# A change to a kernel

A Trainium2 kernel in raw Bass. Each change is traced through the code before it is run; then its result is given, and at the end why.

## The inputs

From the reference program:

~~~python
D_MODEL = 1024
BATCH = 1
SEQ = 512
DEPTH = 2
DEC_BATCH = 8
DEC_SEQ = 1
PAST_LEN = 4096
PAGE_SIZE = 128
N_A_LAYERS = DEPTH // 2
N_B_LAYERS = DEPTH - N_A_LAYERS
N_DENSE = (DEPTH + 1) // 2
N_MOE = DEPTH // 2
DN_HEADS = 6
DN_DK = 128
DN_DV = 128
DN_QK_DIM = DN_HEADS * DN_DK
DN_V_DIM = DN_HEADS * DN_DV
CONV_W = 4
CONV_DIM = 2 * DN_QK_DIM + DN_V_DIM
CHUNK = 64
MLA_HEADS = 6
Q_LORA = 384
KV_LORA = 256
QK_NOPE = 128
QK_ROPE = 64
V_HEAD = 128
ROPE_THETA = 10000.0
Q_BLOCK = 128
MLA_SCALE = (QK_NOPE + QK_ROPE) ** -0.5
N_MEM = 256
MEM_HEADS = 4
MEM_HD = 64
MEM_DIM = MEM_HEADS * MEM_HD
MIX_WIDTH = DN_V_DIM + MEM_DIM
IN_A = CONV_DIM + DN_V_DIM + 2 * DN_HEADS + MEM_DIM
IN_B = Q_LORA + MEM_DIM
D_FF = 2816
N_EXPERTS = 8
TOP_K = 2
D_FF_E = 1408
EPS = 1e-6
kernel_name = "yoco_gdn_mla_memory_decoder_step"
F32 = jnp.float32
~~~

The reference program's inputs, by name, type and shape:

~~~text
x_prompt: float32 [1, 512, 1024]
x_sample: float32 [8, 1, 1024]
cache_mem_k: float32 [2, 8, 256, 4, 64]
cache_mem_v: float32 [2, 8, 256, 4, 64]
cache_ckv: float32 [320, 128, 256]
cache_kpe: float32 [320, 128, 64]
state_delta: float32 [1, 8, 6, 128, 128]
state_conv: float32 [1, 8, 3, 2304]
page_table: int32 [8, 32]
mem_prompt: float32 [1, 256, 1024]
g_mix: float32 [2, 1024]
g_ffn: float32 [2, 1024]
g_final: float32 [1024]
w_in_a: float32 [1, 1024, 3340]
conv_w: float32 [1, 4, 2304]
a_log: float32 [1, 6]
dt_bias: float32 [1, 6]
g_onorm: float32 [1, 128]
w_in_b: float32 [1, 1024, 640]
g_qlora: float32 [1, 384]
w_q_b: float32 [1, 384, 1152]
g_kv: float32 [1024]
w_kv_a: float32 [1024, 320]
g_ckv: float32 [256]
w_uk: float32 [256, 6, 128]
w_uv: float32 [256, 6, 128]
g_mem: float32 [2, 1024]
w_mem_kv: float32 [2, 1024, 512]
w_out: float32 [2, 1024, 1024]
w_gate: float32 [1, 1024, 2816]
w_up: float32 [1, 1024, 2816]
w_down: float32 [1, 2816, 1024]
w_router: float32 [1, 1024, 8]
we_gate: float32 [1, 8, 1024, 1408]
we_up: float32 [1, 8, 1024, 1408]
we_down: float32 [1, 8, 1408, 1024]
~~~

## The kernel

This version passes the check below. Parts that the changes do not touch are left out, as marked.

~~~python
from contextlib import ExitStack
import concourse.bass as bass
from concourse import mybir
F32 = mybir.dt.float32
F32R = mybir.dt.float32r
U8 = mybir.dt.uint8
I32 = mybir.dt.int32
ALU = mybir.AluOpType
ACT = mybir.ActivationFunctionType
X = mybir.AxisListType.X
P = 128
D = 1024
KT = D // P
S = 512
NB = 8
T = S + NB
HALF = T // 2
HALVES = [(0, HALF), (HALF, T)]
NT = S // P
H = 6
HD = 128
CW = 4
QKV = 3 * H
CONV = QKV * HD
IN_A = CONV + H * HD + 2 * H + 256
MEM = 256
MH = 4
MD = 64
QL = 384
KV = 256
ROPE = 64
QH = HD + ROPE
QHP = KV + ROPE
FE = 1408
FB = FE // P
DENSE_PARTS = 2
NE = 8
PAGES = 32
GP = 8
NG = PAGES // GP
PAIRS = NB * PAGES // 2
SP_PAIRS = PAGES // 2
PSLOTS = 8
AHEAD = 2
LAG = 6
WS = 11
DS = 4
DENSE_WS = 8
GU_HIGH, D_HIGH = WS - DENSE_WS, 2
DENSE_USES = [len(range(s, 2 * FB, DENSE_WS)) for s in range(WS)]
DENSE_USES[DENSE_WS:] = [0] * GU_HIGH
BLOCKS = 2 * FB + KT
SPLIT_AHEAD = 2
EXPERT_USES = [6, 5, 6, 5, 4, 4, 6, 6]
EPS = 1e-6
MLA_SCALE = QH ** -0.5
MEM_SCALE = MD ** -0.5
UW = 3 + S + NB * CW
CONVW = UW - 3
LEVELS = 7
SEL = 2 * H
NORM_MIX0, NORM_FFN0, NORM_KV, NORM_MIX1, NORM_FFN1, NORM_FINAL = range(6)
GAIN = {NORM_MIX0: 0, NORM_MIX1: 1, NORM_FFN0: 2, NORM_FFN1: 3, NORM_FINAL: 4, NORM_KV: 5}
GAIN_MEM = 6
SLOTS = 176
ROWS = SLOTS // 2
PASSES = (2 * T + NE * (SLOTS - 1)) // SLOTS
ZROWS = -(-(PASSES + 1) * SLOTS // P)
ZFILL = 4
ZCOLS = 256
NGAIN = 8
NEG = -1e30
def build(nc, a, o):
    (y_prompt, y_sample, p_delta, p_conv, p_ckv, p_kpe, p_mem_k, p_mem_v, s_delta, s_conv, s_ckv, s_kpe) = o
    with ExitStack() as ctx:
        def sb(name, shape, dt=F32):
            return ctx.enter_context(nc.sbuf_tensor(name, shape, dt))[:]
        base = {}
        def fixed(name, shape, dt=F32):
            t = sb(name, shape, dt)
            base[name] = nc.sbuf_base - t.free_size() * 4
            return t
        def rounded(name, shape, over, at=0):
            return nc.alloc_sbuf_tensor_at(name, [P] + list(shape), F32R, offset=base[over] + at)[:]
        def sem(name):
            return ctx.enter_context(nc.semaphore(name))
        slots = nc.dram_tensor("slots", (ZROWS * P, D), F32).ap()
# ... lines 88 to 92 left out
        CF = sb("CF", [P, 5 * P + NE + PASSES + 1])
        order = CF[:, 5 * P:5 * P + NE]
        numbers = CF[:, 5 * P + NE:-1]
        run = CF[:, 5 * P + NE + PASSES:]
        ident, ones, incl, cmask, rotT = (CF[:, i * P:(i + 1) * P] for i in range(5))
        sel = sb("sel", [SEL, SEL, P])
        gains = sb("gains", [P, KT, NGAIN])
        convw = sb("convw", [P, QKV, 28])
        cnew = sb("cnew", [P, QKV, 11])
        g_on = sb("g_on", [P, 1])
        g_ql = sb("g_ql", [P, 3])
# ... lines 104 to 107 left out
        dtb = sb("dtb", [P, H])
        epst = sb("epst", [P, 2])
        wba = sb("wba", [P, KT, 2 * H])
        wrt = sb("wrt", [P, KT, NE])
# ... lines 112 to 118 left out
        def bit(*shape):
            n = 1
            for k in shape:
                n *= k
            v = small[:, taken[0]:taken[0] + n]
            taken[0] += n
            if len(shape) == 2:
                v = v.rearrange("p (a b) -> p a b", a=shape[0])
            if len(shape) == 3:
                v = v.rearrange("p (a b c) -> p a b c", a=shape[0], b=shape[1])
            return v
# ... lines 130 to 157 left out
        BGT = rstd[0:2 * H, :]
        arena_bytes = 102960
        arena = fixed("arena", [P, arena_bytes // 4])
        def place(at, *shape):
            n = 1
            for s in shape:
                n *= s
            assert at % 4 == 0 and at + 4 * n <= arena_bytes, (at, shape)
            v = arena[:, at // 4:at // 4 + n]
            if len(shape) == 2:
                v = v.rearrange("p (a b) -> p a b", a=shape[0])
            if len(shape) == 3:
                v = v.rearrange("p (a b c) -> p a b c", a=shape[0], b=shape[1])
            return v, at + 4 * n
        xtok, q = place(0, 5, D)
        gtok, q = place(q, D)
        cvtok, q = place(q, CONV)
        mtok, q = place(q, 2, D)
        mnT, q = place(q, 2, KT, MEM)
        mscr, q = place(q, D)
        kvT, q = place(q, 2, 4, MEM)
        mkt, q = place(q, 2, 2, MEM)
        qkv, q = place(0, QKV, T)
        zs, q = place(q, H, T)
        mq0, q = place(q, 2, T)
        gdn0 = q
        U, q = place(q, 2, UW + 1)
        Y, q = place(q, 2, CONVW)
        Einv, q = place(gdn0, 3, S)
        nWT, q = place(q, 3, S)
        QKT, q = place(q, 3, S)
        LT, q = place(q, 3, S)
        Dinv, q = place(q, 3, S)
        Xs, q = place(q, 3, S)
        cout, _ = place(q, 2, 512)
        EG, q = place(q, S)
        DT, q = place(q, S)
        t1, _ = place(q, S)
        kbg, q = place(q, S)
        vn, q = place(q, 3, P)
        St, q = place(q, 3, P)
        lmw, q = place(q, 2 * LEVELS * P // 4)
        lmask = lmw.bitcast(U8).rearrange("p (l j) -> p l j", l=2 * LEVELS)
        sqb, q = place(gdn0, 2, T)
        nrb, q = place(q, 2, T)
        Ssb, q = place(q, 2, NB * P)
        ktok, q = place(q, H * P)
        kmask, q = place(q, NB, P)
        D_RING = arena_bytes // 32 * 32 - DS * FB * P * 4
        d_ring, q = place(D_RING, DS, FB * P)
        def placed(name, q, *shape):
            _, end = place(q, *shape)
            return rounded(name, shape, "arena", q), end
# ... lines 211 to 262 left out
        def mem_space(at):
            Pm, q = place(at, 2, NT, MEM)
            PTm, q = place(q, 2, 2, S)
            Kb, q = place(q, 2, 2, MEM)
            prod, q = place(q, 2, MEM)
            Vb, q = place(q, NB, 2, MEM)
            return Pm, PTm, Kb, prod, Vb
        mem_bufs = [mem_space(gdn0), mem_space(mla0)]
        mqs = [mq0, mq1]
        bank = [ctx.enter_context(nc.psum_tensor(f"bank{i}", [P, 512], F32))[:, :] for i in range(8)]
# ... lines 273 to 298 left out
        qkv_ready = sem("qkv_ready")
# ... lines 300 to 306 left out
        l2_sq = sem("l2_sq")
        l2_done = sem("l2_done")
# ... lines 309 to 367 left out
        mem_out = sem("mem_out")
# ... lines 369 to 373 left out
        def page_slot(G):
            k = G % PSLOTS
            if k < NG:
                v = page_slots[:, k, :]
            elif k < PSLOTS - 1:
                v = more_slots[:, k - NG, :]
            else:
                v = w_ring[:, 5:8].rearrange("p s k c -> p (s k c)")
            return v[:, 0:GP * KV].rearrange("p (g c) -> p g c", g=GP), v[:, GP * KV:GP * QHP]
# ... lines 383 to 391 left out
        def claim(pe, key, signal=None, pinned=None):
            b = turn[0] % lanes[0] if pinned is None else pinned
            turn[0] += pinned is None
            n = uses[b]
            uses[b] += 1
            if n:
                pe.wait_ge(bank_free[b], n)
            if signal is None:
                fulls[b] += 1
                signal = bank_full[b], fulls[b]
            result[key] = (b, n) + signal
            return bank[b]
        def full(key):
            return bank_full[result[key][0]]
        def free(key):
            return bank_free[result[key][0]]
        def filled(eng, key):
            b, _, s, v = result[key]
            eng.wait_ge(s, v)
            return bank[b]
        def bank_of(key):
            return bank[result[key][0]]
        def freed(eng, key):
            b, n, _, _ = result[key]
            eng.wait_ge(bank_free[b], n + 1)
        def weights_block(pe, key, rhs, spans):
            s = w_turn[0] % WS
            w_turn[0] += 1
            n = w_uses[s]
            w_uses[s] += 1
            w_order.append((key, s, n))
            pe.wait_ge(w_loaded[s], 16 * (n + 1))
            out = [claim(pe, (key, i), (w_used[s], n + 1)) for i in range(len(spans))]
            for kt in range(KT):
                for i, (lo, hi) in enumerate(spans):
                    mm = pe.matmul(out[i][:, 0:hi - lo], w_ring[:, s, kt, :], rhs[:, kt, lo:hi],
                                   start=(kt == 0), stop=(kt == KT - 1))
            mm.then_inc(w_used[s], 1)
        def block_parts(m):
            if m < 2 * FB:
                return w_ring[:, m % DENSE_WS], w_low[:, m % DENSE_WS], gu_high[:, m % GU_HIGH]
            i = m - 2 * FB
            return d_ring[:, i % DS], d_low[:, i % DS], d_high[:, i % D_HIGH]
        def block_used(eng, e, m, back=0):
            f0, w0, d0 = loops["dense"]
            if m < 2 * FB:
                s = m % DENSE_WS
                eng.wait_ge(w_used[s], e * DENSE_USES[s] + w0[s] + m // DENSE_WS + 1 - back * DENSE_USES[s])
            else:
                i = m - 2 * FB
                eng.wait_ge(d_used[i % DS], e * 2 + d0[i % DS] + i // DS + 1 - back * 2)
        def last_in(ring, m):
            first, total = (0, 2 * FB) if m < 2 * FB else (2 * FB, KT)
            i = m - first
            return (m - ring, 0) if i >= ring else (first + max(x for x in range(total) if x % ring == i % ring), 1)
        block = ctx.enter_context(nc.Block())
        @block.tensor
        def _(pe):
            def norm_sum(i, nth, ktiles=KT, src=None):
                src = hT if src is None else src
                pe.wait_ge(sq_done, nth)
                for hf, (lo, hi) in enumerate(HALVES):
                    b = claim(pe, ("ssq", i, hf))
                    for kt in range(ktiles):
                        mm = pe.matmul(b[:, 0:HALF], ones, src[:, kt, lo:hi], start=(kt == 0), stop=(kt == ktiles - 1))
                    mm.then_inc(full(("ssq", i, hf)), 1)
# ... lines 458 to 475 left out
            b = claim(pe, "convw")
            for j in range(QKV):
                mm = pe.transpose(b[:, j * 28:(j + 1) * 28], cvtok[0:28, j * P:(j + 1) * P], ident[0:28, 0:28])
            mm.then_inc(full("convw"), 1)
# ... lines 480 to 499 left out
            norm_sum(NORM_MIX0, KT)
            pe.wait_ge(h_ready, KT)
            pe.wait_ge(small_in, 112)
            b = claim(pe, "ba")
            for t in range(NT + 1):
                n = P if t < NT else NB
                for kt in range(KT):
                    mm = pe.matmul(b[0:n, t * SEL:(t + 1) * SEL], hT[:, kt, t * P:t * P + n], wba[:, kt, :],
                                   start=(kt == 0), stop=(kt == KT - 1))
            mm.then_inc(full("ba"), 1)
            for blk in range(QKV + H + 2):
                weights_block(pe, ("a", blk), hT, HALVES)
                if blk == 2:
                    pe.wait_ge(g_ready, 1)
                    b = claim(pe, "gcum")
                    pe.matmul(b[:, 0:NT * H], incl, gg[:, 0:NT, :], start=True, stop=True).then_inc(full("gcum"), 1)
                if blk == 4:
                    pe.wait_ge(bg_ready, 1)
                    b = claim(pe, "bgT")
                    for c in range(NT):
                        mm = pe.transpose(b[0:SEL, c * P:(c + 1) * P], BG[:, c, :], ident)
                    mm.then_inc(full("bgT"), 1)
                    b = claim(pe, "bgTs")
                    pe.transpose(b[0:SEL, 0:NB], BG[0:NB, NT, :], ident[0:NB, 0:NB]).then_inc(full("bgTs"), 1)
                if blk == 6:
                    freed(pe, "bgT")
                    freed(pe, "bgTs")
                    b = claim(pe, "bgs")
                    for r in range(SEL):
                        mm = pe.matmul(b[:, r * NB:(r + 1) * NB], sel[:, r, :], BGT[:, S:T], start=True, stop=True)
                    mm.then_inc(full("bgs"), 1)
            pe.wait_ge(cnew_ready, QKV)
            for g in range(5):
                n = min(4, QKV - 4 * g)
                b = claim(pe, ("cn", g))
                for j in range(n):
                    mm = pe.transpose(b[0:11, j * P:(j + 1) * P], cnew[:, 4 * g + j, :], ident)
                mm.then_inc(full(("cn", g)), 1)
            for blk in range(2 * H):
                pe.wait_ge(l2_sq, blk + 1)
                for hf, (lo, hi) in enumerate(HALVES):
                    b = claim(pe, ("l2", blk, hf))
                    pe.matmul(b[:, 0:HALF], ones, sqb[:, blk % 2, lo:hi], start=True, stop=True)\
                      .then_inc(full(("l2", blk, hf)), 1)
            pe.wait_ge(l2_done, 2 * H)
            for grp in range(2):
                heads = [3 * grp + i for i in range(3)]
                for h in heads:
                    b = claim(pe, ("row_b", h))
                    pe.matmul(b, sel[:, h, :], BGT[:, 0:S], start=True, stop=True).then_inc(full(("row_b", h)), 1)
                    b = claim(pe, ("row_g", h))
                    pe.matmul(b, sel[:, H + h, :], BGT[:, 0:S], start=True, stop=True).then_inc(full(("row_g", h)), 1)
                    b = claim(pe, ("kk", h))
                    for c in range(NT):
                        k = qkv[:, H + h, c * P:(c + 1) * P]
                        mm = pe.matmul(b[:, c * P:(c + 1) * P], k, k, start=True, stop=True)
                    mm.then_inc(full(("kk", h)), 1)
                    b = claim(pe, ("qk", h))
                    for c in range(NT):
                        mm = pe.matmul(b[:, c * P:(c + 1) * P], qkv[:, H + h, c * P:(c + 1) * P],
                                       qkv[:, h, c * P:(c + 1) * P], start=True, stop=True)
                    mm.then_inc(full(("qk", h)), 1)
                for lv in range(LEVELS):
# ... lines 563 to 588 left out
                for i, h in enumerate(heads):
                    b = claim(pe, ("kt", h))
                    for c in range(NT):
                        mm = pe.transpose(b[:, c * P:(c + 1) * P], qkv[:, H + h, c * P:(c + 1) * P], ident)
                    mm.then_inc(full(("kt", h)), 1)
                    b = claim(pe, ("vt", h))
# ... lines 595 to 635 left out
            b = claim(pe, "qkd")
            pe.matmul(b[:, 0:H * NB], ones, qkp, start=True, stop=True).then_inc(full("qkd"), 1)
            for h in range(H):
                pe.wait_ge(states_in[h % 2], 16 * (h // 2 + 1))
# ... lines 640 to 664 left out
                def scores(m):
                    r = slice((m % 2) * MD, (m % 2) * MD + MD)
                    for j in range(2):
                        b = claim(pe, ("ms", l, m, j))
                        for i in range(2):
                            t = 2 * j + i
                            mm = pe.matmul(b[:, i * MEM:(i + 1) * MEM], mq[r, m // 2, t * P:(t + 1) * P],
                                           memkT[r, l, m // 2, :], start=True, stop=True)
                        mm.then_inc(full(("ms", l, m, j)), 1)
# ... lines 674 to 720 left out
            def mixer_out(l):
                for blk in range(KT):
                    weights_block(pe, ("o", l, blk), hT, HALVES)
            def product(outs, w_low, w_high, x_lows, x_highs, first, last):
                for out, x in zip(outs, x_highs):
                    pe.matmul(out, w_high, x, start=first, stop=False)
                for out, x in zip(outs, x_lows):
                    pe.matmul(out, w_high, x, start=False, stop=False)
                for out, x in zip(outs, x_highs):
                    mm = pe.matmul(out, w_low, x, start=False, stop=last)
                return mm
# ... lines 732 to 787 left out
            for hf, (lo, hi) in enumerate(HALVES):
                b = claim(pe, ("kper", hf))
                pe.matmul(b[:, 0:HALF], rotT, raw[:, 2, lo:hi], start=True, stop=True).then_inc(full(("kper", hf)), 1)
            norm_sum("ql", 3 * KT + 5, 3, sq1)
            pe.wait_ge(kv_ready, 1)
# ... lines 793 to 808 left out
            for j in range(3):
# ... lines 810 to 815 left out
                for hf, (lo, hi) in enumerate(HALVES):
                    freed(pe, ("qp", j, hf))
                    b = claim(pe, ("qpr", j, hf))
                    pe.matmul(b[:, 0:HALF], rotT, sq1[:, j, lo:hi], start=True, stop=True).then_inc(full(("qpr", j, hf)), 1)
            pe.wait_ge(wkv_in, 32)
            pe.wait_ge(qp_ready, 3)
# ... lines 822 to 833 left out
            def attention_scores(h):
                freed(pe, ("kn", h))
                r = slice((h % 2) * ROPE, (h % 2) * ROPE + ROPE)
                for t in range(NT):
                    n = (t + 1) * P
                    b = claim(pe, ("as", h, t))
                    pe.matmul(b[:, 0:n], qn[:, h, t * P:n], knT[:, h, 0:n], start=True, stop=False)
                    pe.matmul(b[:, 0:n], qp[r, h // 2, t * P:n], kpeT[r, 0:n], start=False, stop=True)\
                      .then_inc(full(("as", h, t)), 1)
# ... lines 843 to 879 left out
            for ct in range(2):
                pe.matmul(b[:, 0:NB * H], ones, ownp[:, ct, :], start=(ct == 0), stop=False)
            pe.matmul(b[:, 0:NB * H], ones[0:ROPE, :], ownp[0:ROPE, 2, :], start=False, stop=True).then_inc(full("own"), 1)
            def turn_pair(k):
                G, j = divmod(k, GP // 2)
# ... lines 885 to 896 left out
            def summed_values(n):
                freed(pe, ("pv", n))
                b = claim(pe, ("pvT", n))
                for ct in range(2):
                    mm = pe.transpose(b[:, ct * H:(ct + 1) * H], pvs[0:H, ct * P:(ct + 1) * P], ident[0:H, 0:H])
                mm.then_inc(full(("pvT", n)), 1)
# ... lines 903 to 907 left out
            for k in range(PAIRS + SP_PAIRS + LAG):
# ... lines 909 to 915 left out
                if 0 <= before < NB and at == 3:
                    pe.wait_ge(pdiag_ready, before + 1)
                    b = claim(pe, ("pmB", before))
                    pe.matmul(b[:, 0:H], ones[0:H, :], pdiag[0:H, :], start=True, stop=True).then_inc(full(("pmB", before)), 1)
                v = k - SP_PAIRS - LAG
                if 0 <= v:
# ... lines 922 to 927 left out
                def value_product(i, ct):
                    if v >= 0:
                        mm = pe.matmul(pv[0:H, ct * P:(ct + 1) * P], Pp2[:, sample % 2, (2 * vpair + i) * H:(2 * vpair + i + 1) * H],
                                       values[:, 2 * vj + i, ct * P:(ct + 1) * P], start=(vpair == 0 and i == 0 and ct == 0),
                                       stop=(vpair == SP_PAIRS - 1 and i == 1), skip_group_check=True)
                        if i and ct and vj == GP // 2 - 1:
                            mm.then_inc(groups_used, 1)
# ... lines 935 to 952 left out
                if v >= 0:
                    n, pair = sample, vpair
                    if pair == 1:
                        pe.wait_ge(psum_ready, n + 1)
                        b = claim(pe, ("ptot", n))
                        pe.matmul(b[:, 0:H], ones, psums, start=True, stop=True).then_inc(full(("ptot", n)), 1)
                    if pair == 2 and n:
                        summed_values(n - 1)
# ... lines 961 to 1000 left out
            def expert_tokens(g, b):
                for j in range(2):
                    for r in range(2):
                        mm = pe.transpose(b[:, j * SLOTS + r * ROWS:j * SLOTS + (r + 1) * ROWS],
                                          hrow[0:ROWS, r, (2 * g + j) * P:(2 * g + j + 1) * P], ident[0:ROWS, 0:ROWS])
                mm.then_inc(hx, 1)
# ... lines 1007 to 1035 left out
                    def results(i):
                        bk = 6 + i % 2
                        pe.wait_ge(bank_free[4 + i % 2], p * 4 + f0[4 + i % 2] + i // 2 + 1)
                        pe.wait_ge(bank_free[bk], p * per[bk] + f0[bk] + 2 + i // 2)
                        for r in range(2):
                            mm = pe.transpose(bank[bk][0:ROWS, r * P:(r + 1) * P], yTe[:, i, r * ROWS:(r + 1) * ROWS], ident)
                        mm.then_inc(yx, 1)
# ... lines 1043 to 1055 left out
        def _(dve):
            steps = [0]
            def link(ins):
                steps[0] += 1
                ins.then_inc(dve_step, 1)
                dve.wait_ge(dve_step, steps[0])
            def norm(i, g, nth, new=True):
                if new:
                    freed(dve, ("ssq", i, 1))
                    link(dve.reciprocal(rstd, rstd))
                for kt in range(KT):
                    dve.scalar_tensor_tensor(out=hT[:, kt, :], in0=xT[:, kt, :], scalar=gains[:, kt, GAIN[g]:GAIN[g] + 1],
                                             in1=rstd, op0=ALU.mult, op1=ALU.mult).then_inc(h_ready, 1)
# ... lines 1069 to 1085 left out
            dve.wait_ge(page_rows_ready, 1)
            link(dve.tensor_scalar(page_f, page_f, float(P // GP), run, ALU.mult, ALU.add))
            dve.tensor_copy(page_rows, page_f).then_inc(page_rows_ready, 1)
            b = filled(dve, "convw")
            dve.tensor_copy(convw.rearrange("p a b -> p (a b)"), b[:, 0:QKV * 28]).then_inc(free("convw"), 1)
            for kt in range(KT):
                b = filled(dve, ("xT", kt))
# ... lines 1093 to 1098 left out
            def gate_inputs():
                b = filled(dve, "ba")
                dve.wait_ge(zeros, 3)
                dve.tensor_copy(GB[:, 0:NT, :], b[:, 0:NT * SEL].rearrange("p (a b) -> p a b", a=NT))
                link(dve.tensor_copy(GB[0:NB, NT, :], b[0:NB, NT * SEL:(NT + 1) * SEL]))
                dve.engine_nop().then_inc(free("ba"), 1)
                dve.wait_ge(small_in, 112)
                link(dve.tensor_tensor(A1, GB[:, :, H:SEL], dtb.unsqueeze(1).to_broadcast([P, 5, H]), ALU.add))
                dve.scalar_tensor_tensor(out=AB, in0=A1, scalar=-1.0, in1=A1, op0=ALU.mult, op1=ALU.max).then_inc(gate_in, 1)
            def gate_values():
                dve.wait_ge(gate_ex, 4)
                link(dve.scalar_tensor_tensor(out=A1, in0=A1, scalar=0.0, in1=E1, op0=ALU.max, op1=ALU.add))
                link(dve.tensor_scalar(EB, EB, 1.0, None, ALU.add))
                dve.scalar_tensor_tensor(out=gg, in0=A1, scalar=-1.0, in1=EA.unsqueeze(1).to_broadcast([P, 5, H]),
                                         op0=ALU.mult, op1=ALU.mult).then_inc(g_ready, 1)
                dve.wait_ge(g_ready, 1)
                link(dve.reciprocal(BG[:, :, 0:H], EB))
                link(dve.tensor_copy(BG[0:NB, NT, H:SEL], gg[0:NB, NT, :]))
            def gate_sums():
                b = filled(dve, "gcum")
                dve.tensor_copy(BG[:, 0:NT, H:SEL], b[:, 0:NT * H].rearrange("p (a b) -> p a b", a=NT)).then_inc(free("gcum"), 1)
                freed(dve, "gcum")
                dve.engine_nop().then_inc(bg_ready, 1)
            def gate_rows():
                filled(dve, "bgT")
                dve.tensor_copy(BGT[:, 0:S], bank_of("bgT")[0:SEL, :]).then_inc(free("bgT"), 1)
                filled(dve, "bgTs")
                dve.tensor_copy(BGT[:, S:T], bank_of("bgTs")[0:SEL, 0:NB]).then_inc(free("bgTs"), 1)
                dve.wait_ge(egc_ready, 1)
                link(dve.tensor_tensor(begc, BG[:, 0:NT, 0:H], egc, ALU.mult))
            gate_inputs()
            for blk in range(QKV):
                u, y = U[:, blk % 2, :], Y[:, blk % 2, :]
                freed(dve, (("a", blk), 1))
                freed(dve, (("a", blk), 0))
                dve.wait_ge(upad, 2 + blk + 1)
                if blk >= 2:
                    dve.wait_ge(qkv_ready, 2 * (blk - 1))
                for j in range(CW):
                    tap = convw[:, blk, 24 + j:25 + j]
                    if j == 0:
                        dve.tensor_scalar(y, u[:, 0:CONVW], tap, None, ALU.mult).then_inc(conv_y, 1)
                    else:
                        dve.wait_ge(conv_y, CW * blk + j)
                        dve.scalar_tensor_tensor(out=y, in0=u[:, j:j + CONVW], scalar=tap, in1=y, op0=ALU.mult,
                                                 op1=ALU.add).then_inc(conv_y, 1)
                if blk == 0:
                    gate_values()
                if blk == 3:
                    gate_sums()
                if blk == 5:
                    gate_rows()
            for blk in range(2 * H):
                freed(dve, ("l2", blk, 1))
                link(dve.reciprocal(nrb[:, blk % 2, :], nrb[:, blk % 2, :]))
                dve.tensor_tensor(qkv[:, blk, :], qkv[:, blk, :], nrb[:, blk % 2, :], ALU.mult).then_inc(l2_done, 1)
            dve.wait_ge(l2_done, 2 * H)
            dve.tensor_tensor(qkp, qkv[:, 0:H, S:T], qkv[:, H:2 * H, S:T], ALU.mult).then_inc(qk_prod, 1)
            bc4 = [P, NT, P]
            dve.wait_ge(mem_out, 128)
            for grp in range(2):
                heads = [3 * grp + i for i in range(3)]
                for i, h in enumerate(heads):
                    dve.wait_ge(eg_ready, h + 1)
                    b = filled(dve, ("row_g", h))
                    for c in range(NT):
                        dve.tensor_scalar(DT[:, c * P:(c + 1) * P], b[:, c * P:(c + 1) * P], BG[:, c, H + h:H + h + 1], 0.0,
                                          ALU.subtract, ALU.min)
# ... lines 1167 to 1186 left out
                        def pick(key, dst, m):
                            b = filled(dve, key)
                            dve.copy_predicated(out=dst.rearrange("p (c i) -> p c i", c=NT),
                                                mask=lmask[:, m, :].unsqueeze(1).to_broadcast(bc4),
                                                data=b.rearrange("p (c i) -> p c i", c=NT)).then_inc(free(key), 1)
# ... lines 1192 to 1289 left out
            def add_to_stream(key, blk, hf):
                b = filled(dve, key)
                lo, hi = HALVES[hf]
                dve.tensor_tensor(xT[:, blk, lo:hi], xT[:, blk, lo:hi], b[:, 0:HALF], ALU.add).then_inc(free(key), 1)
            def dense_mixer(name, parts):
                f0, w0, d0 = loops[name]
                per = [8] * 4 + [7] * 4
                with dve.Fori(0, parts) as e:
                    def low_part(m):
                        raw_block, low, top = block_parts(m)
                        dve.wait_ge(high, e * BLOCKS + m + 1)
                        dve.tensor_tensor(low, raw_block, top.bitcast(F32), ALU.subtract).then_inc(split, 1)
# ... lines 1302 to 1345 left out
            def rotate(dst, src, keys, signal):
                for hf, (lo, hi) in enumerate(HALVES):
                    b = filled(dve, keys[hf])
                    dve.tensor_tensor(rot[:, lo:hi], b[:, 0:HALF], cs[:, 1, lo:hi], ALU.mult).then_inc(free(keys[hf]), 1)
                link(dve.tensor_tensor(dst, src, cs[:, 0, :], ALU.mult))
                freed(dve, keys[1])
                freed(dve, keys[0])
                dve.tensor_tensor(dst, dst, rot, ALU.add).then_inc(signal, 1)
# ... lines 1354 to 1404 left out
            def turned(k):
                if k % 2 == 0:
                    b = filled(dve, ("ckt", k))
                    dve.tensor_copy(ckT[:, k % (AHEAD + 1), :], b).then_inc(free(("ckt", k)), 1)
# ... lines 1409 to 1466 left out
            def over(v):
                return v.unsqueeze(2).to_broadcast([P, 5, NE])
# ... lines 1469 to 1542 left out
            for t in range(NT + 1):
                n = P if t < NT else NB
                y1 = back[0:n, 2 * t, :]
                dve.wait_ge(rooted, t + 1)
                link(dve.reciprocal(outss[0:n, t:t + 1], outss[0:n, t:t + 1]))
                dve.scalar_tensor_tensor(out=y1, in0=y1, scalar=outss[0:n, t:t + 1], in1=gfin[0:n, :],
                                         op0=ALU.mult, op1=ALU.mult).then_inc(normed, 1)
        @block.scalar
        def _(act):
            steps = [0]
            def link(ins):
                steps[0] += 1
                ins.then_inc(act_step, 1)
                act.wait_ge(act_step, steps[0])
            def copy(key, dst, src=None, func=ACT.Copy, scale=1.0):
                b = filled(act, key)
                act.activation(dst, b[:, 0:dst.free_size()] if src is None else src(b), func, scale=scale).then_inc(free(key), 1)
            def squares(ready):
                for kt in range(KT):
                    ready(kt)
                    act.activation(hT[:, kt, :], xT[:, kt, :], ACT.Square).then_inc(sq_done, 1)
            def rms(i, n):
                for hf, (lo, hi) in enumerate(HALVES):
                    b = filled(act, ("ssq", i, hf))
                    act.activation(rstd[:, lo:hi], b[:, 0:HALF], ACT.Sqrt, bias=epst[:, 0:1], scale=1.0 / n)\
                       .then_inc(free(("ssq", i, hf)), 1)
            act.wait_ge(mem_in, 32)
            for t in range(2):
                act.activation(mscr, mtok[:, t, :], ACT.Square, accum_out=memss[:, t:t + 1]).then_inc(mem_sq, 1)
                act.wait_ge(mem_sq, t + 1)
            act.wait_ge(zeros, 3)
            act.activation(memss, memss, ACT.Sqrt, bias=epst[:, 0:1], scale=1.0 / D).then_inc(mem_sq, 1)
            freed(act, "xTs")
            squares(lambda kt: None)
            for l in range(2):
                for blk in range(4):
                    copy((("kv", l, blk), 0), memkT[:, l, blk, :] if blk < 2 else kvT[:, l, blk, :])
                for t in range(2):
                    b = filled(act, ("mtok", l, t))
                    act.activation(mkt[:, l, t, :], b[:, 0:MEM], ACT.Copy)
                    act.activation(memv[:, l, t, :], b[:, MEM:2 * MEM], ACT.Copy).then_inc(free(("mtok", l, t)), 1)
            rms(NORM_MIX0, D)
            def silu(blk):
                act.wait_ge(conv_y, CW * (blk + 1))
                y = Y[:, blk % 2, :]
                act.activation(qkv[:, blk, 0:S], y[:, 0:S], ACT.Silu).then_inc(qkv_ready, 1)
                act.activation(qkv[:, blk, S:T], y[:, S + 3::CW], ACT.Silu).then_inc(qkv_ready, 1)
            for blk in range(QKV + H + 2):
                keys = [(("a", blk), hf) for hf in range(2)]
                if blk < QKV:
                    u = U[:, blk % 2, :]
                    if blk >= 2:
                        act.wait_ge(conv_y, CW * (blk - 1))
                        act.wait_ge(cnew_ready, blk - 1)
                    copy(keys[0], u[:, 3:3 + HALF])
                    b = filled(act, keys[1])
                    act.activation(u[:, 3 + HALF:3 + S], b[:, 0:S - HALF], ACT.Copy)
                    act.activation(u[:, S + 6:UW:CW], b[:, S - HALF:HALF], ACT.Copy).then_inc(free(keys[1]), 1)
                elif blk < QKV + H:
                    for hf, (lo, hi) in enumerate(HALVES):
                        copy(keys[hf], zs[:, blk - QKV, lo:hi], func=ACT.Silu)
                else:
                    for hf, (lo, hi) in enumerate(HALVES):
                        copy(keys[hf], mq0[:, blk - QKV - H, lo:hi])
                if blk == 0:
                    act.wait_ge(gate_in, 1)
                    act.activation(E1, AB, ACT.Exp, scale=-1.0).then_inc(gate_ex, 1)
                    act.wait_ge(gate_ex, 1)
                    act.activation(E1, E1, ACT.Ln, bias=ones[:, 0:1]).then_inc(gate_ex, 1)
                    act.activation(EB, GB[:, :, 0:H], ACT.Exp, scale=-1.0).then_inc(gate_ex, 1)
                    act.activation(EA, alog, ACT.Exp).then_inc(gate_ex, 1)
                if 1 <= blk <= QKV:
                    silu(blk - 1)
                if blk == 5:
                    act.wait_ge(bg_ready, 1)
                    act.activation(egc, BG[:, 0:NT, H:SEL], ACT.Exp).then_inc(egc_ready, 1)
                if blk == 7:
                    b = filled(act, "bgs")
                    act.activation(bsamp.rearrange("p a b -> p (a b)"), b[:, 0:SEL * NB], ACT.Copy)
                    act.activation(egs.rearrange("p a b -> p (a b)"), b[:, H * NB:SEL * NB], ACT.Exp).then_inc(free("bgs"), 1)
            for g in range(5):
                n = min(4, QKV - 4 * g) * P
                if g >= 2:
                    act.wait_ge(co_out[g % 2], 32 * (g // 2))
                b = filled(act, ("cn", g))
                act.activation(cout[0:11, g % 2, 0:n], b[0:11, 0:n], ACT.Copy).then_inc(free(("cn", g)), 1)
            def l2_root(blk):
                q = blk < H
                if blk >= 2:
                    act.wait_ge(l2_done, blk - 1)
                for hf, (lo, hi) in enumerate(HALVES):
                    b = filled(act, ("l2", blk, hf))
                    act.activation(nrb[:, blk % 2, lo:hi], b[:, 0:HALF], ACT.Sqrt, bias=epst[:, 1:2] if q else epst[:, 0:1],
                                   scale=float(HD) if q else 1.0).then_inc(free(("l2", blk, hf)), 1)
            act.wait_ge(conv_y, CW * QKV)
            act.wait_ge(cnew_ready, QKV)
            act.wait_ge(qkv_ready, 2 * QKV)
            for blk in range(2 * H):
                if blk >= 2:
                    filled(act, ("l2", blk - 2, 1))
                act.activation(sqb[:, blk % 2, :], qkv[:, blk, :], ACT.Square).then_inc(l2_sq, 1)
                if blk:
                    l2_root(blk - 1)
            l2_root(2 * H - 1)
            for grp in range(2):
                heads = [3 * grp + i for i in range(3)]
                for i, h in enumerate(heads):
                    b = filled(act, ("row_g", h))
                    if h == 0:
                        act.wait_ge(co_out[0], 96)
                        act.wait_ge(co_out[1], 64)
                    else:
                        act.wait_ge(qg_ready, h)
                        act.wait_ge(glx_ready, h)
                    act.activation(EG, b, ACT.Exp).then_inc(eg_ready, 1)
                    freed(act, ("row_g", h))
# ... lines 1659 to 1663 left out
                for i, h in enumerate(heads):
                    b = filled(act, ("vt", h))
                    for c in range(NT):
                        cc = slice(c * P, (c + 1) * P)
                        ins = act.activation(qkv[:, 2 * H + h, cc], b[:, cc], ACT.Copy, scale=BG[:, c, h:h + 1])
                    ins.then_inc(free(("vt", h)), 1)
                    copy(("wT", h), nWT[:, i, :], scale=-1.0)
                for c in range(NT):
                    for i, h in enumerate(heads):
# ... lines 1673 to 1679 left out
            def head_root(h):
                if h >= 2:
                    act.wait_ge(on_done, h - 1)
                for hf, (lo, hi) in enumerate(HALVES):
                    b = filled(act, ("on", h, hf))
                    act.activation(nrb[:, h % 2, lo:hi], b[:, 0:HALF], ACT.Sqrt, bias=epst[:, 0:1], scale=1.0 / HD)\
                       .then_inc(free(("on", h, hf)), 1)
            for h in range(H):
                freed(act, ("outer", h, 1))
                if h >= 2:
                    filled(act, ("on", h - 2, 1))
                act.activation(sqb[:, h % 2, :], hT[:, h, :], ACT.Square).then_inc(on_sq, 1)
                if h:
                    head_root(h - 1)
# ... lines 1694 to 1696 left out
                def exps(m):
                    for j in range(2):
                        act.wait_ge(ms_max, 8 * l + 2 * m + j + 1)
                        if m >= 2:
                            filled(act, ("mpt", l, m - 2, 1))
                        b = filled(act, ("ms", l, m, j))
                        for i in range(2):
                            ins = act.activation(Pm[:, m % 2, 2 * j + i, :], b[:, i * MEM:(i + 1) * MEM], ACT.Exp,
                                                 bias=mmax[:, m, j, i:i + 1], scale=MEM_SCALE, accum_out=msum[:, m, j, i:i + 1])
                        ins.then_inc(free(("ms", l, m, j)), 1)
# ... lines 1707 to 1721 left out
            def dense_mixer(name, parts):
                f0, w0, d0 = loops[name]
                per = [8] * 4 + [7] * 4
                with act.Fori(0, parts) as e:
                    def high_part(m):
                        raw_block, _, top = block_parts(m)
                        if m < 2 * FB:
                            s = m % DENSE_WS
                            act.wait_ge(w_loaded[s], e * 16 * DENSE_USES[s] + 16 * (w0[s] + m // DENSE_WS + 1))
                        else:
                            i = m - 2 * FB
                            act.wait_ge(d_loaded[i % DS], e * 32 + 16 * (d0[i % DS] + i // DS))
                        last, back = last_in(GU_HIGH if m < 2 * FB else D_HIGH, m)
                        block_used(act, e, last, back)
                        act.activation(top, raw_block, ACT.Copy).then_inc(high, 1)
                    for m in range(SPLIT_AHEAD):
                        high_part(m)
                    for m in range(BLOCKS):
                        if m + SPLIT_AHEAD < BLOCKS:
                            high_part(m + SPLIT_AHEAD)
                        if m < 2 * FB and m % 2 == 0:
# ... lines 1743 to 1745 left out
                            for hf, (lo, hi) in enumerate(HALVES):
                                j = 4 * f + hf
                                act.activation(sg[:, f % 2, lo:hi], bank[j % 8][:, 0:HALF], ACT.Silu).then_inc(bank_free[j % 8], 1)
            act.wait_ge(on_done, H)
            act.wait_ge(sd_out[0], 16 * H // 2)
# ... lines 1751 to 1767 left out
            for j in range(2):
                act.activation(sq1[:, j, :], raw[:, j, :], ACT.Square).then_inc(sq_done, 1)
            for blk in range(5):
                for hf, (lo, hi) in enumerate(HALVES):
# ... lines 1772 to 1775 left out
            for j in range(3):
                act.activation(sq1[:, j, :], qlr[:, j, :], ACT.Square).then_inc(sq_done, 1)
            act.wait_ge(kv_ready, 1)
            rms("ql", QL)
# ... lines 1780 to 1802 left out
            def turned(k):
                if k % (GP // 2) == 0:
                    copy(("kpt", k // (GP // 2)), kpT[:, k // (GP // 2) % 2, :])
                if k % 2:
                    copy(("ckt", k), ckT[:, k % (AHEAD + 1), :])
            for k in range(AHEAD):
                turned(k)
            for k in range(PAIRS + SP_PAIRS + LAG + 2):
# ... lines 1811 to 1818 left out
                if 0 <= n < NB and at == 4:
                    freed(act, ("sc", n))
                    act.activation(Pp2[:, n % 2, :], Pp2[:, n % 2, :], ACT.Exp, scale=MLA_SCALE).then_inc(pexp_ready, 1)
                    act.activation(exn2[:, n % 2, :], exn2[:, n % 2, :], ACT.Exp, scale=MLA_SCALE).then_inc(pexp_ready, 1)
            filled(act, (("o", 1, KT - 1), 0))
            squares(lambda kt: freed(act, (("o", 1, kt), 1)))
# ... lines 1825 to 1866 left out
        def _(pool):
            pool.memset(vnt, 0.0).then_inc(act_split, 1)
            pool.memset(GB, 0.0).then_inc(zeros, 1)
            pool.memset(epst[:, 0:1], EPS).then_inc(zeros, 1)
            pool.memset(epst[:, 1:2], EPS * HD).then_inc(zeros, 1)
            mem_out_k = p_mem_k.rearrange("l b (t p) h d -> l (b t) p (h d)", p=P)
            mem_out_v = p_mem_v.rearrange("l b (t p) h d -> l (b t) p (h d)", p=P)
            for l in range(2):
                for t in range(2):
                    freed(pool, ("mtok", l, t))
                    pool.dma_start(mem_out_k[l, t], mkt[:, l, t, :]).then_inc(mem_out, 16)
                    pool.dma_start(mem_out_v[l, t], memv[:, l, t, :]).then_inc(mem_out, 16)
            pool.dma_start(s_conv[0, :, 0:CW - 2, :], a["state_conv"][0, :, 1:CW - 1, :]).then_inc(out_done, 16)
            filled(pool, (("kv", 1, 3), 0))
# ... lines 1881 to 1884 left out
            def pad(blk):
                if blk >= 2:
                    pool.wait_ge(conv_y, CW * (blk - 1))
                pool.tensor_copy(U[:, blk % 2, 3 + S:UW].rearrange("p (n w) -> p n w", w=CW)[:, :, 0:CW - 1],
                                 convw[:, blk, 0:24].rearrange("p (n w) -> p n w", w=CW - 1)).then_inc(upad, 1)
# ... lines 1890 to 1897 left out
            for g in range(5):
# ... lines 1899 to 1902 left out
                pool.dma_start(s_conv[0, :, CW - 2, cols], cout[3:11, g % 2, 0:n]).then_inc(co_out[g % 2], 16)
            pool.wait_ge(l2_done, 2 * H)
            pool.wait_ge(mem_out, 128)
            eye4 = ident.unsqueeze(1).to_broadcast([P, NT, P])
            for grp in range(2):
# ... lines 1908 to 1913 left out
                for i, h in enumerate(heads):
                    pool.wait_ge(eg_ready, h + 1)
                    filled(pool, ("qk", h))
                    pool.tensor_tensor(qkv[:, h, 0:S], qkv[:, h, 0:S], EG, ALU.mult).then_inc(qg_ready, 1)
                for i, h in enumerate(heads):
                    freed(pool, ("ds", h, NT - 1))
# ... lines 1920 to 1982 left out
            def pass_rows(p):
                return slots[bass.ds(p * SLOTS, SLOTS)].rearrange("(r q) c -> q r c", r=2)
# ... lines 1985 to 2003 left out
            for t in range(NT + 1):
# ... lines 2005 to 2007 left out
                else:
                    pool.dma_start(y_sample.rearrange("n s c -> (n s) c"), back[0:NB, 2 * t, :]).then_inc(out_done, 16)
            pool.wait_ge(mem_out, 128)
            pool.wait_ge(co_out[0], 96)
            pool.wait_ge(co_out[1], 64)
# ... lines 2013 to 2019 left out
            def load(dst, src, signal):
                sp.dma_start(dst, src).then_inc(signal, 16)
            def rows(w):
                return w.rearrange("(k p) c -> p k c", p=P)
# ... lines 2024 to 2088 left out
            def memory_rows(l):
                Pm, PTm, Kb, prod, Vb = mem_bufs[l]
                ck = a["cache_mem_k"][l].rearrange("n (t p) h d -> n p t (h d)", p=P)
                cv = a["cache_mem_v"][l].rearrange("n (t p) h d -> n p t (h d)", p=P)
                for n in range(NB):
                    if n >= 2:
                        sp.wait_ge(kb_used, NB * l + n - 1)
                    load(Kb[:, n % 2], ck[n], kb_in[n % 2])
                    load(Vb[:, n], cv[n], v_in)
            def dense_mixer(name, parts, wg, wu, wd):
                f0, w0, d0 = loops[name]
                with sp.Fori(0, parts) as e:
                    for k in range(2 * FB):
                        s = k % DENSE_WS
                        sp.wait_ge(w_used[s], e * DENSE_USES[s] + w0[s] + k // DENSE_WS)
                        load(w_ring[:, s, :, :], (wu if k % 2 else wg)(e, k // 2), w_loaded[s])
                    for i in range(KT):
                        s, r = i % DS, i // DS
                        sp.wait_ge(d_used[s], e * 2 + d0[s] + r)
                        load(d_ring[:, s, :].rearrange("p (f c) -> p f c", f=FB), wd(e, i), d_loaded[s])
# ... lines 2109 to 2151 left out
_INS = ['x_prompt', 'x_sample', 'cache_mem_k', 'cache_mem_v', 'cache_ckv', 'cache_kpe', 'state_delta', 'state_conv',
# ... lines 2153 to 2155 left out
_OUTS = [(1, S, D), (NB, 1, D), (1, 1, H, HD, HD), (1, 1, CW - 1, CONV), (1, S, KV), (1, S, ROPE),
         (2, 1, MEM, MH, MD), (2, 1, MEM, MH, MD), (1, NB, H, HD, HD), (1, NB, CW - 1, CONV), (NB, 1, KV), (NB, 1, ROPE)]
def constants():
# ... lines 2159 to 2185 left out
    cos, sin = np.tile(np.cos(ang), (4, 1)), np.tile(np.sin(ang), (4, 1))
    rope = np.concatenate([cos, sin], 1).astype(np.float32)
    return {"const_f32": f, "const_sel": sel.reshape(SEL, -1), "const_masks": masks.reshape(P, -1).view(np.int32), "const_rope": rope}
def kernel(**inputs):
    import numpy as np
    import concourse.bacc as bacc
    from concourse.bass_utils import run_bass_kernel_spmd
    nc = bacc.Bacc("TRN2", target_bir_lowering=False, num_devices=1)
    arrays = {f"in_{n}": np.ascontiguousarray(inputs[n]) for n in _INS}
    arrays.update({f"in_{n}": v for n, v in constants().items()})
    aps = {n[3:]: nc.dram_tensor(n, v.shape, mybir.dt.from_np(v.dtype), kind="ExternalInput").ap() for n, v in arrays.items()}
    outs = [nc.dram_tensor(f"out_{i}", s, F32, kind="ExternalOutput").ap() for i, s in enumerate(_OUTS)]
    build(nc, aps, outs)
    r = run_bass_kernel_spmd(nc, [arrays], core_ids=[0])
    return tuple(r.results[0][f"out_{i}"] for i in range(len(_OUTS)))
~~~

## The check

Each version is built for the chip and then run in the instruction-level simulator with its race detector on. The run must end, and the outputs must be finite and agree with the reference within bounds. A version can fail by a data race, a semaphore race, a deadlock, NaN or inf, wrong values, a read of memory that it has not written, or a refusal by the build. The simulator fills memory that was never written with NaN and refuses most reads of bytes that still belong to an earlier tile. The race detector takes semaphore waits and drains, with what follows from them, as order. Queue order serves between TensorE's matmuls and transposes, except in the row-tile case below; on another engine it does not order a compute instruction's write after an earlier compute instruction's read, whatever the distance. It also counts as data races, when nothing orders them, two engines on one PSUM bank and 32-partition quadrant, reads included; two matmuls from different row tiles of one tiling mode into one bank and quadrant; and two Pool instructions in which different Q7 cores both read or both write the same 16 partitions, the cores being counted from each operand's start partition. A wait on an engine's compute instruction covers its earlier compute instructions. Most reads of SBUF or PSUM bytes last written under another tensor's name are refused, padding included.

## Change 1, to the kernel above

~~~diff
--- before.py
+++ after.py
@@ -59,6 +59,7 @@
 CONVW = UW - 3
 LEVELS = 7
 SEL = 2 * H
+LENGTH_AT = [6, 9, 12, 15] + [QKV + i for i in range(2 * H - 4)]
 NORM_MIX0, NORM_FFN0, NORM_KV, NORM_MIX1, NORM_FFN1, NORM_FINAL = range(6)
 GAIN = {NORM_MIX0: 0, NORM_MIX1: 1, NORM_FFN0: 2, NORM_FFN1: 3, NORM_FINAL: 4, NORM_KV: 5}
 GAIN_MEM = 6
@@ -183,6 +184,8 @@
         gdn0 = q
         U, q = place(q, 2, UW + 1)
         Y, q = place(q, 2, CONVW)
+        sq0, q = place(q, 2, T)
+        nr0, q = place(q, 2, T)
         Einv, q = place(gdn0, 3, S)
         nWT, q = place(q, 3, S)
         QKT, q = place(q, 3, S)
@@ -509,6 +512,13 @@
             mm.then_inc(full("ba"), 1)
             for blk in range(QKV + H + 2):
                 weights_block(pe, ("a", blk), hT, HALVES)
+                if blk in LENGTH_AT:
+                    i = LENGTH_AT.index(blk)
+                    pe.wait_ge(l2_sq, i + 1)
+                    for hf, (lo, hi) in enumerate(HALVES):
+                        b = claim(pe, ("l2", i, hf))
+                        pe.matmul(b[:, 0:HALF], ones, sq0[:, i % 2, lo:hi], start=True, stop=True)\
+                          .then_inc(full(("l2", i, hf)), 1)
                 if blk == 2:
                     pe.wait_ge(g_ready, 1)
                     b = claim(pe, "gcum")
@@ -535,12 +545,6 @@
                 for j in range(n):
                     mm = pe.transpose(b[0:11, j * P:(j + 1) * P], cnew[:, 4 * g + j, :], ident)
                 mm.then_inc(full(("cn", g)), 1)
-            for blk in range(2 * H):
-                pe.wait_ge(l2_sq, blk + 1)
-                for hf, (lo, hi) in enumerate(HALVES):
-                    b = claim(pe, ("l2", blk, hf))
-                    pe.matmul(b[:, 0:HALF], ones, sqb[:, blk % 2, lo:hi], start=True, stop=True)\
-                      .then_inc(full(("l2", blk, hf)), 1)
             pe.wait_ge(l2_done, 2 * H)
             for grp in range(2):
                 heads = [3 * grp + i for i in range(3)]
@@ -1126,6 +1130,10 @@
                 dve.tensor_copy(BGT[:, S:T], bank_of("bgTs")[0:SEL, 0:NB]).then_inc(free("bgTs"), 1)
                 dve.wait_ge(egc_ready, 1)
                 link(dve.tensor_tensor(begc, BG[:, 0:NT, 0:H], egc, ALU.mult))
+            def unit_length(blk):
+                freed(dve, ("l2", blk, 1))
+                link(dve.reciprocal(nr0[:, blk % 2, :], nr0[:, blk % 2, :]))
+                dve.tensor_tensor(qkv[:, blk, :], qkv[:, blk, :], nr0[:, blk % 2, :], ALU.mult).then_inc(l2_done, 1)
             gate_inputs()
             for blk in range(QKV):
                 u, y = U[:, blk % 2, :], Y[:, blk % 2, :]
@@ -1148,10 +1156,11 @@
                     gate_sums()
                 if blk == 5:
                     gate_rows()
+                if blk - 2 in LENGTH_AT:
+                    unit_length(LENGTH_AT.index(blk - 2))
             for blk in range(2 * H):
-                freed(dve, ("l2", blk, 1))
-                link(dve.reciprocal(nrb[:, blk % 2, :], nrb[:, blk % 2, :]))
-                dve.tensor_tensor(qkv[:, blk, :], qkv[:, blk, :], nrb[:, blk % 2, :], ALU.mult).then_inc(l2_done, 1)
+                if LENGTH_AT[blk] + 2 >= QKV:
+                    unit_length(blk)
             dve.wait_ge(l2_done, 2 * H)
             dve.tensor_tensor(qkp, qkv[:, 0:H, S:T], qkv[:, H:2 * H, S:T], ALU.mult).then_inc(qk_prod, 1)
             bc4 = [P, NT, P]
@@ -1587,6 +1596,14 @@
                 y = Y[:, blk % 2, :]
                 act.activation(qkv[:, blk, 0:S], y[:, 0:S], ACT.Silu).then_inc(qkv_ready, 1)
                 act.activation(qkv[:, blk, S:T], y[:, S + 3::CW], ACT.Silu).then_inc(qkv_ready, 1)
+            def l2_root(blk):
+                q = blk < H
+                if blk >= 2:
+                    act.wait_ge(l2_done, blk - 1)
+                for hf, (lo, hi) in enumerate(HALVES):
+                    b = filled(act, ("l2", blk, hf))
+                    act.activation(nr0[:, blk % 2, lo:hi], b[:, 0:HALF], ACT.Sqrt, bias=epst[:, 1:2] if q else epst[:, 0:1],
+                                   scale=float(HD) if q else 1.0).then_inc(free(("l2", blk, hf)), 1)
             for blk in range(QKV + H + 2):
                 keys = [(("a", blk), hf) for hf in range(2)]
                 if blk < QKV:
@@ -1613,6 +1630,16 @@
                     act.activation(EA, alog, ACT.Exp).then_inc(gate_ex, 1)
                 if 1 <= blk <= QKV:
                     silu(blk - 1)
+                if blk - 1 in LENGTH_AT:
+                    l2_root(LENGTH_AT.index(blk - 1))
+                if blk + 1 in LENGTH_AT:
+                    i = LENGTH_AT.index(blk + 1)
+                    if i == 0:
+                        act.wait_ge(mem_out, 128)
+                    if i >= 2:
+                        filled(act, ("l2", i - 2, 1))
+                    act.wait_ge(qkv_ready, 2 * (i + 1))
+                    act.activation(sq0[:, i % 2, :], qkv[:, i, :], ACT.Square).then_inc(l2_sq, 1)
                 if blk == 5:
                     act.wait_ge(bg_ready, 1)
                     act.activation(egc, BG[:, 0:NT, H:SEL], ACT.Exp).then_inc(egc_ready, 1)
@@ -1620,30 +1647,16 @@
                     b = filled(act, "bgs")
                     act.activation(bsamp.rearrange("p a b -> p (a b)"), b[:, 0:SEL * NB], ACT.Copy)
                     act.activation(egs.rearrange("p a b -> p (a b)"), b[:, H * NB:SEL * NB], ACT.Exp).then_inc(free("bgs"), 1)
+            l2_root(2 * H - 1)
             for g in range(5):
                 n = min(4, QKV - 4 * g) * P
                 if g >= 2:
                     act.wait_ge(co_out[g % 2], 32 * (g // 2))
                 b = filled(act, ("cn", g))
                 act.activation(cout[0:11, g % 2, 0:n], b[0:11, 0:n], ACT.Copy).then_inc(free(("cn", g)), 1)
-            def l2_root(blk):
-                q = blk < H
-                if blk >= 2:
-                    act.wait_ge(l2_done, blk - 1)
-                for hf, (lo, hi) in enumerate(HALVES):
-                    b = filled(act, ("l2", blk, hf))
-                    act.activation(nrb[:, blk % 2, lo:hi], b[:, 0:HALF], ACT.Sqrt, bias=epst[:, 1:2] if q else epst[:, 0:1],
-                                   scale=float(HD) if q else 1.0).then_inc(free(("l2", blk, hf)), 1)
             act.wait_ge(conv_y, CW * QKV)
             act.wait_ge(cnew_ready, QKV)
             act.wait_ge(qkv_ready, 2 * QKV)
-            for blk in range(2 * H):
-                if blk >= 2:
-                    filled(act, ("l2", blk - 2, 1))
-                act.activation(sqb[:, blk % 2, :], qkv[:, blk, :], ACT.Square).then_inc(l2_sq, 1)
-                if blk:
-                    l2_root(blk - 1)
-            l2_root(2 * H - 1)
             for grp in range(2):
                 heads = [3 * grp + i for i in range(3)]
                 for i, h in enumerate(heads):
~~~

### Trace

1. The hunks, in order.
- `LENGTH_AT` = [6, 9, 12, 15, 18, 19, ..., 25], 12 entries.
- New arena views `sq0`, `nr0`, [2, T] each, after `Y`.
- PE: the "l2" matmuls move into the block loop at `blk in LENGTH_AT`, read `sq0`, wait `l2_sq`, claim banks.
- PE: the old "l2" loop goes.
- DVE: `unit_length` on `nr0`, `qkv`, `l2_done`.
- DVE: it is called at blk 8, 11, 14, 17 (i = 0..3), then for i = 4..11 after the loop.
- ACT: `l2_root` moves up and writes `nr0`.
- ACT: root at blk = LENGTH_AT[i]+1, Square into `sq0` at LENGTH_AT[i]-1; waits on `mem_out`, `qkv_ready`, bank full.
- ACT: `l2_root(11)` now precedes the "cn" copies; the old block goes.

2. Bytes. T = 520, a row is 2080 B. `qkv` 18 rows = 37440, `zs` ends at 49920, `mq0` at 54080 = `gdn0`. UW = 547: `U` 2·548·4 = 4384, ends 58464. `Y` 2·544·4 = 4352, ends 62816. `sq0` is 62816..66976, `nr0` 66976..71136, well under 102960. The next `place` restarts at `gdn0`, so no later offset moves. `place` returns views of the one tensor `arena`, so the name is unchanged.

3. Earlier tenants. `xtok` ends 20480, `gtok` 24576, `cvtok` 33792, `mtok` 41984, `mnT` 58368, `mscr` 62464, `kvT` 70656, `mkt` 74752. So `sq0` lies over `kvT` (layer 0 blocks and layer 1 block 0), and `nr0` over the rest of `kvT` and the first 480 B of `mkt`.
Is the DMA out of `mkt` finished before `nr0` slot 1 (69056..71136) is written? Four pairs of DMAs raise `mem_out` by 16 each, total 128. `act.wait_ge(mem_out, 128)` stands at blk 5, before the first Square; the first slot-1 root is at blk 10. Closed by that wait.
Is `kvT` finished? ACT writes `kvT[:, l, blk, :]` for blk 2, 3 in `copy`. Those copies precede `silu(0)`, and `act.wait_ge(qkv_ready, 2)` covers ACT's earlier instructions. The PE readers of `kvT` (the "mtok" results) are in left-out lines before `norm_sum(NORM_MIX0, KT)`. `copy(keys[0], ...)` waits on `w_used`, raised by later PE matmuls, which covers every earlier PE instruction.

4. Later tenants. `Einv` 54080..60224, `nWT` ..66368, `QKT` ..72512 overlap `sq0` and `nr0`. The last reader of `sq0` is PE's ("l2", 11) matmul; the last reader of `nr0` is the multiply in `unit_length(11)`. PE, DVE and Pool all wait `l2_done >= 12` before the group phase, and that count follows both readers. ACT enters through `filled(act, ("row_g", 0))`, which follows PE's wait. `cout` starts at 54080 + 6·6144 = 90944 and is clear of both.

5. Removed waits. `U` and `Y` lie under `Einv` and `nWT`. ACT keeps its waits on `conv_y`, `cnew_ready` and `qkv_ready >= 36`. For DVE and Pool: Square 11 at blk 24 waits `qkv_ready >= 24`, but root 11 comes later in ACT's stream than `silu(17)` (blk 18). A wait on root 11's `free` covers it, so `l2_done >= 12` implies the last read of `Y`. It no longer implies `cnew_ready >= QKV`. The `cnew` writers are left out. PE keeps `pe.wait_ge(cnew_ready, QKV)` before "row_g", and DVE's first group write follows `filled(dve, ("row_g", h))`, so DVE stays ordered. Pool's left-out writes come after its `cout` DMAs, which depend on the "cn" copies and so on `cnew_ready`.

6. Data order for i = 0. ACT blk 5: `silu(4)`, wait `qkv_ready >= 2` (met by `silu(0)` at blk 1), Square, `l2_sq` = 1. PE blk 6 waits `l2_sq >= 1` and writes two banks. ACT blk 7 roots into `nr0[:, 0]`. DVE blk 8: `freed(dve, ("l2", 0, 1))` waits on the second root, which covers the first; `link` orders reciprocal before multiply. The multiply overwrites `qkv[:, 0]` after the Square's read through `l2_sq`, bank full, bank free. Later, Square i sits at blk LENGTH_AT[i]-1 ≥ i+1, so `2*(i+1)` is already issued: i = 4 at blk 17 needs 10.

7. Slot reuse. `sq0[:, i % 2]` is rewritten after `filled(act, ("l2", i - 2, 1))`, which covers both matmuls of i-2. `nr0[:, i % 2]` is rewritten after `l2_done >= i - 1`, the multiply of i-2. Both ordered.

8. Deadlock, data waits. Root 2 (ACT blk 13) needs `l2_done >= 1` from DVE blk 8; root 3 (blk 16) needs DVE blk 11. Root 4 (blk 19) needs i = 2 at DVE blk 14; root 5 (blk 20) needs i = 3 at DVE blk 17, which needs root 3 and ACT's blk 17 copies. DVE's tail: `unit_length(4)` needs root 4; root 6 (blk 21) needs it. In the tail ACT blk b runs copies of a_b, root b-19, Square b-13 after `filled` of ("l2", b-15, 1); with i = b-13 corrected: at blk 18, Square 5 waits on l2_3; at blk 19, Square 6 waits on l2_4 (PE blk 18); at blk 24, Square 11 waits on l2_9 (PE blk 23). PE blk b needs the Square from ACT blk b-1. Each wait points backwards. The roots run at blk b for i = b-15, up to root 10 at blk 25, then `l2_root(11)`. Twelve squares, roots and multiplies.

9. Deadlock, bank ring. `lanes[0]` is left out; with eight banks a claim waits on the release of the claim eight earlier. Tail order: a18, l2_4, a19, l2_5, two claims each. l2_4 is released at ACT blk 19, which needs a19, at most four claims later. Around blk 6: a6 (2), l2_0 (2), bgs, a7 (2), a8. l2_0 and bgs are released at ACT blk 7, needing a7, five to six claims after l2_0's first. Within eight. "bgT" and "bgTs" are released by DVE blk 5; `freed(pe, "bgT")` follows l2_0, whose Square at ACT blk 5 needs `conv_y >= 20` (DVE blk 4) only. `gate_rows` needs `egc_ready`, raised at ACT blk 5 after the `mem_out` wait, which depends on earlier work alone. At the end, "cn" claims follow l2_11, released by `l2_root(11)`, which now precedes the "cn" copies; that order makes no cycle.

10. Semaphores and banks. `l2_sq` has one producer (ACT) and `l2_done` one (DVE), both in ascending i. Each l2 bank has one PE writer and one ACT reader, releasing once per claim. The PE block is traced first, so `result` holds the keys. Operands match the old instructions in shape and memory. The reciprocal into `nr0` follows an unwaited conv `scalar_tensor_tensor` on other bytes.

11. No fault was found on the printed lines. The riskiest new access is the root's write of `nr0[:, 1]` over `mkt`, closed by `act.wait_ge(mem_out, 128)`. The residual risk is a left-out reader of `kvT` or a ring narrower than eight banks. The forecast is a pass.

Verdict before the run: it passes the check (chance of passing: 80 in 100).

### Result

The version passed the check.

## Why change 1 passed

A near version failed with a data race:

~~~text
RaceCondition: Single-core race (core 0)
WRITE(arena) without proper synchronization with prior op READ(arena) that updates mem_out to 16, but this WRITE only waited on mem_out >= 0. The prior op is SDMA packets on SWDGE queue 0 (qPoolDynamic) engines 0,1,2,3,4,5,6,7,8,9,10,11,12,13,14,15 (#0 on engine 0).
Prior Instruction I-12840 :  PL DMACopy wait:S[bank_free3]>=3 out=[dt.float32@out_6_set:[[256, 128], [1, 256]]] in=[dt.float32@arena_set+17664:[[25740, 128], [1, 256]]] queue=qPoolDynamic mode=Copy oob_is_err=True cce_op=AluOpType.bypass single_packet=False ant_dge_precooked=False  update:S[mem_out]+=16
[cut]
~~~

From that version to this one:

~~~diff
--- before.py
+++ after.py
@@ -1635,4 +1635,6 @@
                 if blk + 1 in LENGTH_AT:
                     i = LENGTH_AT.index(blk + 1)
+                    if i == 0:
+                        act.wait_ge(mem_out, 128)
                     if i >= 2:
                         filled(act, ("l2", i - 2, 1))
~~~

The tight spot is `nr0`. `sq0` takes arena bytes 62816..66976 and `nr0` takes 66976..71136, so slot 1 (69056..71136) covers the first 480 B of `mkt`, which starts at 70656. Pool's DMA of `mkt[:, 0, 0, :]` to `mem_out_k` reads those bytes.

The near version's message names that DMA. I-12840 reads `arena_set+17664`, and 17664·4 = 70656, for 256 elements, and it raises `mem_out` by 16. The write had "only waited on mem_out >= 0". The writer is cut from the message. It is likely the second-half Sqrt of `l2_root(1)` at blk 10, bytes 70096..71136.

The rule comes from the message: a compute write over a DMA's source must be ordered after that DMA's completion, here by a wait on `mem_out`. The Trainium skill, "DMA: Bandwidth & Descriptors", likewise makes the full completion increment the only ordering an author has. `act.wait_ge(mem_out, 128)` at blk 5 counts all eight DMAs (8·16) and precedes every root. The later reciprocal and multiply on DVE inherit the order through `freed(dve, ("l2", blk, 1))`.

The original kernel did not need this wait on ACT for the lengths. `sqb` and `nrb` end at 62400, below `mkt`, and DVE and Pool wait on `mem_out` before the group phase. Behaviour on a chip was not run.

The trace in hindsight. The forecast was right. Step 3 decided it: it found the 480 B overlap with `mkt` and the `mem_out` wait.

False steps:
- Step 4, "`Einv` 54080..60224 ... overlap `sq0` and `nr0`": `Einv` ends before `sq0` starts at 62816; of the three views named, `nWT` and `QKT` overlap.
- Step 8, "root b-19": the root at blk b is b-15, as the step later says.
- Step 9, "five to six claims after l2_0's first": a7's claims come three and four later (l2_0's second, bgs, then a7).
- Step 9, "needs `conv_y >= 20` (DVE blk 4) only": that Square also waits on `mem_out >= 128` and `qkv_ready >= 2`, and it follows blk 5's copies, which wait on `cnew_ready >= 4` and on a5's banks.

Steps 3 (`kvT` readers), 5 (`cnew` writers, Pool's group writes) and 9 (eight lanes assumed) rested on left-out lines. The result settles these doubts for the simulator only: no race, no ring deadlock.

To carry over. When a change adds arena views and writes them earlier than before, add up their byte ranges against the earlier views of the same arena. Where an outbound DMA reads those bytes, check that the new writer waits for that DMA's full completion count.
